# A change to a kernel

A Trainium2 kernel in Tile. Each change is traced through the code before it is run; then its result is given, and at the end why.

## The inputs

From the reference program:

~~~python
D_MODEL = 1024
BATCH = 1
SEQ = 512
DEPTH = 2
EPS = 1e-6
NEG_INF = -1e30
FORCED_SCORE = 1e9
NSA_HEADS = 8
NSA_KV_GROUPS = 2
NSA_HEAD_DIM = 64
CMP_BLOCK = 32
CMP_STRIDE = 16
CMP_HIDDEN = 256
SEL_BLOCK = 64
SEL_TOP_N = 16
WINDOW = 512
NSA_Q_BLOCK = 64
MLA_HEADS = 8
MLA_Q_RANK = 256
MLA_KV_RANK = 128
MLA_NOPE_DIM = 64
MLA_ROPE_DIM = 32
MLA_V_DIM = 64
ROPE_THETA = 10000.0
ATTN_Q_BLOCK = 128
REL_BUCKETS = 32
REL_MAX_DIST = 128
CONV_WIDTH = 3
D_FF = 2816
N_EXPERTS = 8
TOP_K = 2
D_FF_EXPERT = 1408
MOE_ROW_BLOCK = 256
NSA_Q_W = NSA_HEADS * NSA_HEAD_DIM
NSA_KV_W = NSA_KV_GROUPS * NSA_HEAD_DIM
NSA_GATE_W = NSA_HEADS * 3
EVEN_IN_SIZES = (NSA_Q_W,) + (NSA_KV_W,) * 6 + (NSA_GATE_W, MLA_Q_RANK, MLA_KV_RANK, MLA_ROPE_DIM)
EVEN_IN_W = sum(EVEN_IN_SIZES)
MIX_OUT_W = NSA_HEADS * NSA_HEAD_DIM + MLA_HEADS * MLA_V_DIM
kernel_name = 'hybrid_nsa_mla_shortconv_moe'
~~~

The reference program's inputs, by name, type and shape:

~~~text
x: float32 [1, 512, 1024]
rel_bias: float32 [32, 8]
ev_mix_norm: float32 [1, 1024]
ev_w_in: float32 [1, 1024, 1720]
nsa_q_norm: float32 [1, 64]
nsa_k_norm: float32 [1, 3, 64]
nsa_cmp_pos: float32 [1, 2, 32, 64]
nsa_cmp_w1: float32 [1, 2, 2048, 256]
nsa_cmp_w2: float32 [1, 2, 256, 64]
mla_cq_norm: float32 [1, 256]
mla_ckv_norm: float32 [1, 128]
mla_w_uq: float32 [1, 256, 768]
mla_w_ukv: float32 [1, 128, 1024]
mla_q_norm: float32 [1, 96]
mla_k_norm: float32 [1, 96]
ev_w_out: float32 [1, 1024, 1024]
ev_ffn_norm: float32 [1, 1024]
ffn_w_gate: float32 [1, 1024, 2816]
ffn_w_up: float32 [1, 1024, 2816]
ffn_w_down: float32 [1, 2816, 1024]
od_mix_norm: float32 [1, 1024]
od_w_in: float32 [1, 1024, 3072]
conv_w: float32 [1, 3, 1024]
od_w_out: float32 [1, 1024, 1024]
od_ffn_norm: float32 [1, 1024]
moe_w_router: float32 [1, 1024, 8]
moe_b_router: float32 [1, 8]
moe_w_gate: float32 [1, 8, 1024, 1408]
moe_w_up: float32 [1, 8, 1024, 1408]
moe_w_down: float32 [1, 8, 1408, 1024]
~~~

## The kernel

This version passes the check below. Parts that the changes do not touch are left out, as marked.

~~~python
import math
from contextlib import ExitStack
from itertools import count
import numpy as np
import concourse.bass as bass
import concourse.tile as tile
from concourse import mybir
from concourse.bass import ds
from concourse.masks import make_identity
from concourse._compat import with_exitstack
F32 = mybir.dt.float32
F32R = mybir.dt.float32r
# ... lines 13 to 15 left out
OP = mybir.AluOpType
AX = mybir.AxisListType
PSUM = bass.MemoryType.PSUM
DRAM = bass.MemoryType.DRAM
ET = mybir.EngineType
T = 512
D = 1024
NT = T // 128
KD = D // 128
# ... lines 25 to 27 left out
EPS = 1e-6
BIG = 1e30
FF = 2816
NF = FF // 128
E = 8
FE = 1408
NFE = FE // 128
XT = 32
AHEAD = 2
# ... lines 37 to 42 stand in the diff
CW = 2048
PW = 1024
IN_GROUPS = ((0, 512), (512, 512), (1024, 256), (1280, 440))
MOE_GROUPS = ((0, 512), (512, 512), (1024, 384))
DN_BLOCKS = ((0, 4), (4, 4), (8, 3))
def ffn_order():
    order, waiting = [], []
    for f in range(NF):
        order.append(("up", f))
        if f % 2 == 1:
            if waiting:
                order.append(("down", waiting.pop(0)))
            if f % 4 == 1:
                waiting.append((0, 2) if f == 1 else (f - 3, 4))
    return order + [("down", w) for w in waiting]
FFN_ORDER = ffn_order()
def _kblocks(w, n):
    k = w.shape[0] // 128
    return np.ascontiguousarray(w.reshape(k, 128, n).transpose(1, 0, 2)).reshape(-1)
def _pair(ws):
    return np.concatenate([_kblocks(w, w.shape[1]).reshape(128, -1) for w in ws], axis=1).reshape(-1)
def lay_out(i):
# ... lines 65 to 67 left out
    a["w_ev_in"] = np.concatenate([_kblocks(w[kb * 512:(kb + 1) * 512, c:c + n], n)
                                   for c, n in IN_GROUPS for kb in range(2)])
    w = f["nsa_cmp_w1"][0]
    a["w_cmp1"] = np.concatenate([_kblocks(w[s, kb * 1024:(kb + 1) * 1024], 256)
                                  for s in range(2) for kb in range(2)])
# ... lines 73 to 78 left out
    a["w_ev_out"] = np.concatenate([_kblocks(w[kb * 512:(kb + 1) * 512, c:c + 512], 512)
                                    for kb in range(2) for c in (0, 512)])
    w = f["od_w_out"][0]
    a["w_od_out"] = np.concatenate([_kblocks(w[kb * 512:(kb + 1) * 512, c:c + 512], 512)
                                    for c in (0, 512) for kb in range(2)])
    col = lambda w, j: w[:, j * 128:(j + 1) * 128]
    g, u = f["ffn_w_gate"][0], f["ffn_w_up"][0]
    a["w_gu"] = np.concatenate([_pair([col(g, j), col(u, j)]) for j in range(NF)])
    w = [col(f["od_w_in"][0], b * KD + j) for j in range(KD) for b in (1, 2, 0)]
    a["w_od_in"] = np.concatenate([_pair(w[j:j + 2]) for j in range(0, 3 * KD, 2)])
    w = f["ffn_w_down"][0]
    a["w_down"] = np.concatenate([_kblocks(w[r:r + 256], D) for r in range(0, FF, 256)])
    for name, src in (("w_eg", "moe_w_gate"), ("w_eu", "moe_w_up")):
        w = f[src][0]
        a[name] = np.stack([np.concatenate([_kblocks(w[e, kb * 512:(kb + 1) * 512, c:c + n], n)
                                            for c, n in MOE_GROUPS for kb in range(2)]) for e in range(E)])
# ... lines 95 to 105 left out
    pp[:, PP_CONV:PP_CONV + 24] = f["conv_w"][0].reshape(3, KD, 128).transpose(2, 1, 0).reshape(128, 24)
    pp[:, PP_WR:PP_WR + 64] = f["moe_w_router"][0].reshape(KD, 128, E).transpose(1, 0, 2).reshape(128, 64)
# ... lines 108 to 114 left out
PP_GQ, PP_GK, PP_CQ, PP_CKV, PP_MQ, PP_MK, PP_POS, PP_CONV, PP_WR = 0, 1, 4, 6, 7, 8, 9, 41, 65
# ... lines 116 to 153 left out
class Buf:
    def __init__(self, region, shape, dtype):
        self.region, self.shape, self.dtype = region, shape, dtype
        self.log, self.tile, self.before, self.over = [], None, None, False
        self.last, region.last = region.last, self
    def start(self):
        if self.before is None:
            last = self.last
# ... lines 162 to 165 left out
    def __call__(self):
        if self.tile is None:
            self.tile = self.region.pool.tile(self.shape, self.dtype, name=self.region.tag, tag=self.region.tag, bufs=1)
# ... lines 169 to 173 left out
    def touch(self, op, part, write):
        assert not self.over, self.region.tag
        deps = set(self.start())
        deps.update(o for o, p, w in self.log if (w or write) and (p is None or part is None or p == part))
        self.log.append((op, part, write))
        return deps
class View:
    def __init__(self, buf, part, cut):
        self.buf, self.part, self.cut = buf, part, cut
# ... lines 183 to 186 left out
class Region:
    def __init__(self, pool, tag):
        self.pool, self.tag, self.last = pool, tag, None
    def buf(self, shape, dtype=F32):
        return Buf(self, shape, dtype)
class Ring:
    def __init__(self, *regions):
        self.regions, self.n = regions, 0
    def buf(self, shape, dtype=F32):
        self.n += 1
        return self.regions[(self.n - 1) % len(self.regions)].buf(shape, dtype)
class Plan:
    RATE = {"PE": (0.01, 2400.0), "ACT": (0.052, 1200.0), "DVE": (0.069, 960.0), "POOL": (0.15, 476.0),
            "DMA": (0.0, 720.0)}
    WAIT = {("PE", "PE"): 0.06, ("ACT", "ACT"): 0.04, ("DVE", "DVE"): 0.13, ("POOL", "POOL"): 0.1,
            ("PE", "ACT"): 0.2, ("PE", "DVE"): 0.2, ("ACT", "PE"): 0.28, ("DVE", "PE"): 0.25,
            ("ACT", "DVE"): 0.14, ("DVE", "ACT"): 0.12, ("ACT", "POOL"): 0.16, ("DVE", "POOL"): 0.16,
            ("POOL", "ACT"): 0.07, ("POOL", "DVE"): 0.06}
    def __init__(self):
        self.ops = []
    def add(self, engine, n, issue, reads=(), writes=()):
        fixed, rate = self.RATE[engine]
        op = len(self.ops)
        deps = set()
        for bufs, write in ((reads, False), (writes, True)):
            for b in bufs:
                buf, part = b if isinstance(b, tuple) else (b, None)
                deps |= buf.touch(op, part, write)
        deps.discard(op)
        self.ops.append((engine, fixed + n / rate, issue, deps))
    def run(self):
        n = len(self.ops)
        after = [[] for _ in range(n)]
        for j, (_, _, _, deps) in enumerate(self.ops):
            for d in deps:
                after[d].append(j)
        engine = [o[0] for o in self.ops]
        wait = lambda d, j: 2.0 if engine[d] == "DMA" else self.WAIT.get((engine[d], engine[j]), 0.2)
# ... lines 225 to 229 left out
        free = dict.fromkeys(self.RATE, 0.0)
# ... lines 231 to 234 left out
        for _ in range(n):
            start, _, j = min((max(free[e], ready[j]), -rest[j], j) for e in can for j in can[e])
            e, cost, issue, _ = self.ops[j]
            can[e].remove(j)
            free[e] = start + cost
            issue()
            for a in after[j]:
                left[a] -= 1
                ready[a] = max(ready[a], free[e] + wait(j, a))
                if not left[a]:
                    can[self.ops[a][0]].add(a)
class Weights:
    def __init__(self, nc):
        self.nc = nc
        self.chunks, self.raw, self.pieces = [], {}, []
        self.raw_free, self.part_free = [], []
        self.loaded = self.ready = self.used = 0
    def room(self, pool, raw, parts):
        self.raw_free += [(pool, f"{pool.name}r{i}") for i in range(raw)]
        self.part_free += [(pool, f"{pool.name}p{i}") for i in range(parts)]
    def add(self, src, offset, *shapes, keep=False):
        m = sum(k * n for k, n in shapes)
        at = 0
        for k, n in shapes:
            self.add_part(src, offset, m, at, k, n, keep)
            at += k * n
        return offset + 128 * m
# ... lines 262 to 267 stand in the diff
                ap, m = self.chunks[self.loaded]
                pool, tag = slot = self.raw_free.pop(0)
                t = pool.tile([128, PW], F32, name=tag, tag=tag, bufs=1)
                self.nc.sync.dma_start(t[:, :m], ap)
                self.raw[self.loaded] = t, slot
                self.loaded += 1
            elif (pieces and self.ready < len(self.pieces) and self.pieces[self.ready].chunk in self.raw
                  and self.part_free):
                pieces -= 1
                p = self.pieces[self.ready]
                self.ready += 1
# ... lines 279 to 284 stand in the diff
                self.nc.vector.tensor_tensor(p.t[:, 1, :m], src, p.t[:, 0, :m].bitcast(F32), op=OP.subtract)
                if p.keep:
                    p.raw, p.raw_slot = self.raw.pop(p.chunk)
                else:
                    self.raw_free.append(self.raw.pop(p.chunk)[1])
            else:
                return
    def use(self):
        while self.ready <= self.used:
            before = self.ready
            self.pump(1)
            assert self.ready > before
        self.used += 1
        return self.pieces[self.used - 1]
    def done(self, *pieces, splits=99):
        self.part_free += [p.slot for p in pieces]
        self.pump(splits)
    def let_go(self, *pieces):
        self.raw_free += [p.raw_slot for p in pieces]
        self.pump(0)
    def resume(self, chunks, ahead):
        self.loaded, self.ready = chunks, self.used
        self.used -= ahead
        held = [p.slot[1] for p in self.pieces[self.used:self.ready]]
# ... lines 309 to 321 stand in the diff
        for _ in range(halves):
            self.grow()
    def grow(self):
        for u, v in (("h", self.h), ("l", self.l)):
            tag = f"{self.tag}{len(v)}{u}"
            v.append(self.pool.tile([128, 4, T], F32R, name=tag, tag=tag, bufs=1))
    @classmethod
    def of(cls, h, l):
        a = cls.__new__(cls)
        a.h, a.l = h, l
        return a
    def hi(self, k, s):
        return self.h[k // 4][:, k % 4, s]
    def lo(self, k, s):
        return self.l[k // 4][:, k % 4, s]
@with_exitstack
def kernel_body(ctx: ExitStack, tc: tile.TileContext, A, out, stop=None):
    nc = tc.nc
    PE, DVE, ACT, POOL = nc.tensor, nc.vector, nc.scalar, nc.gpsimd
    ctx.enter_context(tc.manual_schedule())
    cst = ctx.enter_context(tc.tile_pool(name="cst", bufs=1))
    small = ctx.enter_context(tc.tile_pool(name="small", bufs=2))
    dram = ctx.enter_context(tc.tile_pool(name="scratch", bufs=1, space=DRAM))
    lx = ctx.enter_context(ExitStack())
    act = lx.enter_context(tc.tile_pool(name="act", bufs=1))
# ... lines 347 to 350 left out
    def bcast(row, n, off=0):
        return bass.AP(tensor=row.tensor, offset=row.offset + off, ap=[[0, 128], [1, n]])
    def load_gain(n):
        nc.sync.dma_start(gain, bcast(A["gains"], D, n * D))
# ... lines 355 to 358 left out
    POOL.memset(mhalf, -0.5)
    W = Weights(nc)
    wx = ctx.enter_context(ExitStack())
    def weight_room(name, raw, parts):
        W.room(wx.enter_context(tc.tile_pool(name=name, bufs=1, side="right")), raw, parts)
    weight_room("wa", 0, 3)
    def add_pairs(src, off, times, k, n):
        for _ in range(times):
            for half in range(2):
                W.add_part(src, off, 2 * k * n, half * k * n, k, n)
            off += 128 * 2 * k * n
    for s in MIX_ORDER:
        if s in range(4):
            c, n = IN_GROUPS[s]
            add_pairs(A["w_ev_in"], D * c, 2, 2, n)
        elif s in ("c0", "c1"):
            add_pairs(A["w_cmp1"], 128 * 4096 * int(s[1]), 2, 4, 256)
        elif s == "c2":
            W.add(A["w_cmp2"], 0, (4, DH))
        elif s in ("lq0", "lq1"):
            W.add(A["w_uq"], 128 * 768 * int(s[2]), (2, 384))
        elif s == "lkv":
            W.add(A["w_ukv"], 0, (1, 1024))
    add_pairs(A["w_ev_out"], 0, 4, 2, 512)
# ... lines 383 to 389 stand in the diff
    off = 0
    for _ in range(3 * KD // 2):
        off = W.add(A["w_od_in"], off, (KD, 128), (KD, 128))
    off = 0
    for _ in range(4):
        off = W.add(A["w_od_out"], off, (2, 512), (2, 512))
    ng, nd = D * FE, FE * D
    for e in range(E):
        off = e * ng
        for _, n in MOE_GROUPS:
            for a in ("w_eg", "w_eu"):
                W.add(A[a], off, (2, n), (2, n), keep=True)
                W.add(A[a], off + 128 * 4 * n, (2, n), (2, n), keep=True)
            off += 128 * 8 * n
        off = e * nd
        for c in range(2):
            for _, n in DN_BLOCKS:
                off = W.add(A["w_ed"], off, (2, 512), (n - 2, 512), keep=True)
    def mm3(o, lh, ll, rh, rl, start, stop):
        PE.matmul(o, lh, rh, start=start, stop=False)
        PE.matmul(o, lh, rl, start=False, stop=False)
        PE.matmul(o, ll, rh, start=False, stop=stop)
    def split(hi, lo, src):
        ACT.copy(hi, src)
        DVE.tensor_tensor(lo, src, hi.bitcast(F32), op=OP.subtract)
    def rsqrt_mean(dst, ss, n):
        p, m = ss.shape[0], ss.shape[1]
        DVE.tensor_scalar(dst, ss, 1.0 / n, EPS, op0=OP.mult, op1=OP.add)
        POOL.tensor_tensor(dst, dst, mhalf[:p, :m], op=OP.pow)
    def normer(xT, tile_of, psum, tag, kept=lambda i, xn: None):
        xs, sums, halves, factors = {}, {}, {}, {}
        left, right = slice(0, D // 2), slice(D // 2, D)
        def early(i):
            xn = xs[i] = tile_of()
            ss = halves[i] = work.tile([128, 1], F32, name="sh")
            ACT.activation(xn[:, left], x[i][:, left], AF.Square, accum_out=ss)
            DVE.tensor_scalar(ss, ss, D * EPS, None, op0=OP.add)
        def squares(i):
            ss = sums[i] = small.tile([128, 1], F32, name="ss")
            if i in halves:
                ACT.activation(xs[i][:, right], x[i][:, right], AF.Square, accum_out=ss)
# ... lines 431 to 433 left out
        def factor(i):
            rs = factors[i] = small.tile([128, 1], F32, name="rs")
            if i in halves:
                DVE.tensor_scalar(rs, sums[i], halves[i], 1.0 / D, op0=OP.add, op1=OP.mult)
                POOL.tensor_tensor(rs, rs, mhalf[:, :1], op=OP.pow)
            else:
                rsqrt_mean(rs, sums[i], D)
        def scale(i):
            for s in (left, right) if i in halves else (slice(0, D),):
# ... lines 443 to 448 left out
        def transpose(i):
            xn = xs.pop(i)
            for b in range(2):
                pt = psum.tile([128, 4, 128], F32, name="pt", tag=tag)
                for j in range(4):
                    PE.transpose(pt[:, j], xn[:, (4 * b + j) * 128:(4 * b + j + 1) * 128], ident)
                split(xT.h[b][:, :, i * 128:(i + 1) * 128], xT.l[b][:, :, i * 128:(i + 1) * 128], pt)
# ... lines 456 to 459 left out
    with ExitStack() as l0:
        plan = Plan()
        op = plan.add
        mix = l0.enter_context(tc.tile_pool(name="mix", bufs=1))
        bank = l0.enter_context(tc.tile_pool(name="bank", bufs=1, space=PSUM))
# ... lines 465 to 477 left out
        def halves(hi, lo, src, n, dst, reads, scale=None):
            if scale is None:
                op("ACT", n, lambda: ACT.copy(hi(), src()), reads, dst[:1])
                op("DVE", n, lambda: DVE.tensor_tensor(lo(), src(), hi().bitcast(F32), op=OP.subtract),
                   [*reads, dst[0]], dst[1:])
            else:
                op("ACT", n + 110, lambda: ACT.activation(hi(), src(), AF.Copy, scale=scale()), reads, dst[:1])
                op("DVE", n + 60, lambda: DVE.scalar_tensor_tensor(lo(), src(), scale(), hi().bitcast(F32), op0=OP.mult,
                                                              op1=OP.subtract), [*reads, dst[0]], dst[1:])
        def factors(buf, rs, ss, n, width):
            op("DVE", n, lambda: DVE.tensor_scalar(rs(), ss(), 1.0 / width, EPS, op0=OP.mult, op1=OP.add), (), [buf])
            op("POOL", 70 + 78 * n, lambda: POOL.tensor_tensor(rs(), rs(), mhalf[:rs().shape[0], :n], op=OP.pow), (), [buf])
        chunk_bufs = {}
        def take():
            j = W.used
            W.used += 1
            p = W.pieces[j]
            if p.chunk not in chunk_bufs:
                ap, size = W.chunks[p.chunk]
                raw = chunk_bufs[p.chunk] = raws.buf([128, PW])
                op("DMA", size, lambda: nc.sync.dma_start(raw()[:, :size], ap), (), [raw])
            raw = chunk_bufs[p.chunk]
            part = parts.buf([128, 2, PW], F32R)
            m = p.k * p.n
            p.slot = (part.region.pool, part.region.tag)
            src = lambda: raw()[:, p.at:p.at + m]
            def high():
                p.t = part()
                ACT.copy(p.t[:, 0, :m], src())
            op("ACT", m + 50, high, [raw], [part])
            op("DVE", m, lambda: DVE.tensor_tensor(p.t[:, 1, :m], src(), p.t[:, 0, :m].bitcast(F32), op=OP.subtract),
# ... lines 509 to 561 left out
            op("DVE", D + 60, lambda: DVE.scalar_tensor_tensor(xn(), x(), rs(), gb(), op0=OP.mult, op1=OP.mult),
               [x, sm, gb], [xn])
# ... lines 564 to 566 left out
                def transpose(b=b, pt=pt):
                    for j in range(4):
                        PE.transpose(pt()[:, j], xn()[:, (4 * b + j) * 128:(4 * b + j + 1) * 128], ident)
# ... lines 570 to 587 left out
        def project(gi, evac):
            n = IN_GROUPS[gi][1]
            pos = [early_u.buf([128, 512]) for _ in range(NT)]
            for kb in range(4):
                p, part = take()
                for i in range(NT):
                    def go(i=i, kb=kb, p=p):
                        s = slice(i * 128, (i + 1) * 128)
                        for k in range(2):
                            a = 2 * kb + k
                            mm3(pos[i]()[:, :n], Xh[a // 4]()[:, a % 4, s], Xl[a // 4]()[:, a % 4, s], p.hi(k), p.lo(k),
                                a == 0, a == KD - 1)
# ... lines 600 to 607 left out
            op("DVE", n * width, lambda: DVE.tensor_reduce(ss(), sq()[:, :n * width].rearrange("p (n d) -> p n d", d=width),
                                                           axis=AX.X, op=OP.add), [sq], [sm])
# ... lines 610 to 613 left out
            op("DVE", 512, lambda: DVE.tensor_tensor(qn()[:, i].rearrange("p (h d) -> p h d", d=DH),
                                                     p().rearrange("p (h d) -> p h d", d=DH),
                                                     rs()[:, :, None].to_broadcast([128, 8, DH]), op=OP.mult),
               [p, sm], [qn[i]])
# ... lines 618 to 641 left out
            op("DVE", 1, lambda: DVE.tensor_scalar(sm()[:, 1:2], sm()[:, 1:2], 2.0, None, op0=OP.mult), (), [sm])
# ... lines 643 to 647 left out
            op("DVE", 24, lambda: DVE.tensor_scalar(gates()[:, i], gates()[:, i], 1.0, None, op0=OP.add), (), [gates[i]])
# ... lines 649 to 651 left out
        op("DVE", 1, lambda: DVE.tensor_scalar(gq8, pp[:, PP_GQ:PP_GQ + 1], DH ** -0.5, None, op0=OP.mult), [consts], [gq8b])
        def transposes(reads, src, n=128, ring=early_t):
            pt = ring.buf([128, T])
            def go():
                for i in range(NT):
                    PE.transpose(pt()[:n, i * 128:(i + 1) * 128], src(i), ident)
# ... lines 658 to 665 left out
                op("DVE", 570, lambda s=s, o=o, t=t: DVE.scalar_tensor_tensor(
                    t()[o], pt()[s], gq8[s], t()[s].bitcast(F32), op0=OP.mult, op1=OP.subtract), [pt, gq8b, t[0]], [t[1]])
# ... lines 668 to 683 left out
                    op("DVE", 256, lambda g=g, hf=hf, c=c, n=n, pos=pos: DVE.tensor_tensor(
                        c()[:, :, g, :n], CT()[:, :, g, hf:], pos[:, :, None].to_broadcast([128, 8, n]), op=OP.add),
                       [CT], [c[g]])
        def compress(s):
            pb = early_t.buf([128, 512])
            p = lambda: pb()[:64, :256]
            for q in range(4):
                w, part = take_whole()
                c = CD[s][q // 2]
                def go(q=q, w=w, c=c):
                    for k in range(4):
                        PE.matmul(p(), c()[:, 4 * (q % 2) + k].rearrange("p g c -> p (g c)"), w(k),
                                  start=q == 0 and k == 0, stop=q == 3 and k == 3)
# ... lines 697 to 699 left out
            op("DVE", 256, lambda: DVE.tensor_scalar(t(), t(), 0.044715, 1.0, op0=OP.mult, op1=OP.add), (), [t])
            op("DVE", 256, lambda: DVE.tensor_tensor(t(), p(), t(), op=OP.mult), [pb], [t])
            op("ACT", 256, lambda: ACT.activation(t(), t(), AF.Tanh, scale=math.sqrt(2.0 / math.pi)), (), [t])
            op("DVE", 256, lambda: DVE.tensor_scalar(t(), t(), 1.0, 0.5, op0=OP.add, op1=OP.mult), (), [t])
            op("DVE", 256, lambda: DVE.tensor_tensor(hc()[:, s], p(), t(), op=OP.mult), [pb, t], [hc[s]])
        def compress2():
            w, part = take()
            pcs = []
            for s in range(2):
# ... lines 709 to 716 left out
                def go(s=s, h=h, pc=pc):
                    for j in range(2):
                        mm3(pc()[:64], h()[:, 0, j], h()[:, 1, j], w.hi(2 * s + j), w.lo(2 * s + j), j == 0, j == 1)
# ... lines 720 to 727 left out
            op("DVE", 128, lambda: DVE.tensor_scalar(kc(), pk()[:64][:, None, :].to_broadcast([64, 2, DH]), rs(), None,
                                                     op0=OP.mult), [pk, sm], [t])
# ... lines 730 to 747 left out
                op("POOL", 64, lambda a=a, j=j, t=t, gg=gg: POOL.tensor_tensor(rt()[:, a, j], t, gg, op=OP.mult), [consts], [rt])
# ... lines 749 to 754 left out
                    op("POOL", n, lambda j=j, half=half: POOL.tensor_tensor(v(j), src(j), tabs(2 * half + j), op=OP.mult),
                       [*reads, rt], [t[j]])
                op("POOL", n, lambda half=half, o=o: POOL.tensor_tensor(dst(half), v(0), v(1), op=o), [t], writes)
# ... lines 758 to 773 left out
        def up_q(i, c, wq, part):
            pb, t, sm = early_u.buf([128, 512]), spare.buf([128, 512]), tiny.buf([128, 32])
            p4 = lambda: pb()[:, :384].rearrange("p (h d) -> p h d", d=96)
            raw = lambda: t()[:, 384:].rearrange("p (h d) -> p h d", d=32)
            ss, rs = lambda: sm()[:, :4], lambda: sm()[:, 4:8]
            s = slice(i * 128, (i + 1) * 128)
            def go():
                for k in range(2):
                    PE.matmul(pb()[:, :384], mq[k]()[:, s], wq(k), start=k == 0, stop=k == 1)
# ... lines 783 to 786 left out
            op("DVE", 384, lambda: DVE.tensor_reduce(ss(), t()[:, :384].rearrange("p (h d) -> p h d", d=96), axis=AX.X,
                                                     op=OP.add), [t["s"]], [sm])
            factors(sm, rs, ss, 4, 96)
            op("DVE", 256, lambda: DVE.tensor_tensor(q4()[:, :, :64], p4()[:, :, :64], rs()[:, :, None].to_broadcast(
                [128, 4, 64]), op=OP.mult), [pb, sm], [qm[i, c]])
            op("DVE", 128, lambda: DVE.tensor_tensor(raw(), p4()[:, :, 64:], rs()[:, :, None].to_broadcast([128, 4, 32]),
                                                     op=OP.mult), [pb, sm], [t["r"]])
# ... lines 794 to 808 left out
            op("DVE", 256, lambda: DVE.tensor_reduce(ss(), sq(), axis=AX.X, op=OP.add), [t], [sm])
            op("DVE", 4, lambda: DVE.tensor_scalar(ss(), ss(), krss()[:, i:i + 1], None, op0=OP.add), [krss], [sm])
            factors(sm, rs, ss, 4, 96)
            op("DVE", 256, lambda: DVE.tensor_tensor(k4()[:, :, :64], k4()[:, :, :64], rs()[:, :, None].to_broadcast(
                [128, 4, 64]), op=OP.mult), [sm], [km[i, c]])
            op("POOL", 128, lambda: POOL.tensor_tensor(k4()[:, :, 64:], krr()[:, i, None, :].to_broadcast([128, 4, 32]),
                                                       rs()[:, :, None].to_broadcast([128, 4, 32]), op=OP.mult),
               [krr, sm], [km[i, c]])
# ... lines 817 to 857 left out
            op("DVE", 256, lambda: DVE.tensor_tensor(t(), pb(), CB()[:, :, 24 - 8 * i:56 - 8 * i], op=OP.add), [pb, CB], [t])
            op("DVE", 256, lambda: DVE.tensor_reduce(m8(0), t(), axis=AX.X, op=OP.max), [t], [sm])
            op("POOL", 256, lambda: POOL.tensor_tensor(t(), t(), wide(0), op=OP.subtract), [sm], [t])
            op("ACT", 256, lambda: ACT.activation(t(), t(), AF.Exp), (), [t])
            op("DVE", 256, lambda: DVE.tensor_reduce(m8(1), t(), axis=AX.X, op=OP.add), [t], [sm])
            op("DVE", 8, lambda: DVE.reciprocal(m8(1), m8(1)), (), [sm])
            op("DVE", 8, lambda: DVE.tensor_tensor(m8(2), m8(1), gates()[:, i, 0:24:3], op=OP.mult), [gates], [sm])
            if i == 0:
                op("DVE", 8, lambda: DVE.tensor_scalar(m8(2), m8(2), cc[:, CC_VALID:CC_VALID + 1], None, op0=OP.mult),
                   (), [sm])
            op("POOL", 256, lambda: POOL.tensor_tensor(Pc[i % 2]()[:, :, :32], t(), wide(2), op=OP.mult), [t, sm], [Pc[i % 2]])
# ... lines 869 to 881 left out
                op("DVE", nk, lambda c=c, hh=hh, pb=pb, prob=prob: DVE.tensor_tensor_reduce(
                    out=prob(), in0=pb()[:, :nk], in1=TB[g]()[:, hh, T - nk:], op0=OP.add, op1=OP.min, scale=-1.0,
                    scalar=3e38, accum_out=ml(0)[:, c]), [pb, TB[g]], [P[hh], sm[hh]])
# ... lines 885 to 896 left out
        lows, sums = Ring(rs_[1]), Ring(rs_[2])
# ... lines 898 to 912 left out
        def values(P, i, g, b):
            for kt in range(-1 if b == 0 else 0, i + 1):
                pt, pp_ = Tt.buf([128, 4, 128]), split_bufs.buf([128, 2, 4, 128], F32R)
                def transpose(kt=kt, pt=pt):
                    for hh in range(4):
                        src = Pc[i % 2]()[:, 4 * g + hh] if kt < 0 else P()[:, hh, kt * 128:(kt + 1) * 128]
                        PE.transpose(pt()[:, hh], src, ident)
# ... lines 920 to 944 left out
        for n in range(len(items) + AHEAD):
            if n < len(items):
                if items[n][1:] == (0, 0):
                    cmp_scores(items[n][0])
                waiting.append(scores(*items[n]))
# ... lines 950 to 959 left out
        pair, sums = [], Ring(rv[0])
        S2, F2 = Ring(*banks[:2]), Ring(banks[2])
        def head_transposes(h, a):
            src, col = ((qm, PP_MQ), (km, PP_MK))[a]
# ... lines 964 to 1005 left out
                def transpose(kt=kt, pt=pt):
                    for i in range(kt, NT):
                        PE.transpose(pt()[:, i * 128:(i + 1) * 128], P()[:, i, kt * 128:(kt + 1) * 128], ident)
# ... lines 1009 to 1022 left out
        for h in range(H + 2):
            if h < H:
                waiting.append(latent_scores(h))
# ... lines 1026 to 1030 left out
        for c in range(2):
            ws = [take(), take()]
            for i in range(NT):
                p = F2.buf([128, 512])
                s = slice(i * 128, (i + 1) * 128)
                for kb in range(2):
                    def go(p=p, s=s, kb=kb, w=ws[kb][0]):
                        for k in range(2):
                            mm3(p(), oh[0]()[:, 2 * kb + k, s], ol[0]()[:, 2 * kb + k, s], w.hi(k), w.lo(k),
                                kb == 0 and k == 0, kb == 1 and k == 1)
# ... lines 1041 to 1052 left out
    psA = ctx.enter_context(tc.tile_pool(name="psA", bufs=4, space=PSUM))
    psB = ctx.enter_context(tc.tile_pool(name="psB", bufs=4, space=PSUM))
    lb = ctx.enter_context(ExitStack())
    bpool = lb.enter_context(tc.tile_pool(name="bpool", bufs=1))
    work = lb.enter_context(tc.tile_pool(name="work", bufs=1))
    row_tile = lambda: work.tile([128, D], F32, name="xn", tag="hT", bufs=6)
    def out_proj(y, blocks, mid, end, between=lambda: None):
        first, last = blocks[0], blocks[-1]
# ... lines 1061 to 1076 left out
        for i in range(NT):
            p = psB.tile([128, 512], F32, name="po", tag="g")
            for j, kb in enumerate(blocks):
                pair(p, kb, i, ws[j])
                if j == half - 1:
                    mid(i)
                if kb == last:
                    DVE.tensor_tensor(x[i][:, 512:], p, x[i][:, 512:], op=OP.add)
                    end(i)
                if i == NT - 1 and j < half:
                    W.done(ws[j], splits=0)
        W.done(*ws[half:], splits=0)
    def out_rest(y, norm, transpose):
        ws, ps = [], {}
        def part(i, n):
            if n == len(ws):
                ws.append(W.use())
            c, kb = divmod(n, 2)
            if kb == 0:
                ps[c, i] = (psA, psB)[c].tile([128, 512], F32, name="po", tag="pg"[c])
            s = slice(i * 128, (i + 1) * 128)
            for k in range(2):
                mm3(ps[c, i], y.hi(4 + 2 * kb + k, s), y.lo(4 + 2 * kb + k, s), ws[n].hi(k), ws[n].lo(k),
                    kb == 0 and k == 0, kb == 1 and k == 1)
            if kb == 1:
                cs = slice(512 * c, 512 * c + 512)
                DVE.tensor_tensor(x[i][:, cs], ps[c, i], x[i][:, cs], op=OP.add)
            if i == NT - 1:
                W.done(ws[n], splits=0)
# ... lines 1106 to 1140 left out
    xT = Act(bpool, "b")
    norm, transpose = normer(xT, row_tile, psA, "p")
# ... lines 1143 to 1148 left out
    hT = {}
    everything = slice(0, T)
    def product(p, w, s):
        for k in range(KD):
            mm3(p[:, s], w.hi(k), w.lo(k), xT.hi(k, s), xT.lo(k, s), k == 0, k == KD - 1)
    def first(n, late, finish):
        ws = []
        ps = [psB.tile([128, T], F32, name="pg", tag="g") for _ in range(n)]
        for half in range(2):
            for j in range(n):
                if half == 0:
                    ws.append(W.use())
                product(ps[j], ws[j], slice(256 * half, 256 * half + 256))
                if half == 0 and j in late:
                    late[j]()
                if half == 1:
                    W.done(ws[j])
                    if j in finish:
                        finish[j](ps)
        return ps
    def product_of_next():
        w = W.use()
        p = psB.tile([128, T], F32, name="pg", tag="g")
        product(p, w, everything)
# ... lines 1173 to 1179 stand in the diff
        split(hT[f][:, 0], hT[f][:, 1], sg)
    def ff_down(f0, nf, mid, end):
        ws = [W.use() for _ in range(nf)]
        for i in range(NT):
            s = slice(i * 128, (i + 1) * 128)
            ps = [psA.tile([128, 512], F32, name="pd", tag="p") for _ in range(2)]
            for f in range(nf):
                for c in range(2):
                    cs = slice(c * 512, c * 512 + 512)
                    mm3(ps[c], hT[f0 + f][:, 0, s], hT[f0 + f][:, 1, s], ws[f].hi(0, cs), ws[f].lo(0, cs),
                        f == 0, f == nf - 1)
                if f == nf // 2 - 1:
                    mid(i)
                if i == NT - 1 and f < nf // 2:
                    W.done(ws[f])
            for c in range(2):
                cs = slice(c * 512, c * 512 + 512)
                DVE.tensor_tensor(x[i][:, cs], ps[c], x[i][:, cs], op=OP.add)
            end(i)
# ... lines 1199 to 1206 stand in the diff
                if stop == 2:
                    ff_down(*f, nothing, dump)
                    return
                xT2 = Act(act, "a")
                norm, transpose = normer(xT2, row_tile, psA, "p")
                ff_down(*f, *handover(norm, transpose))
            else:
# ... lines 1214 to 1222 stand in the diff
    zs = [work.tile([128, T + 2], F32, name=f"z{j}") for j in range(2)]
    for z in zs:
# ... lines 1225 to 1231 stand in the diff
        w = [pp[:, PP_CONV + 3 * j + a:PP_CONV + 3 * j + a + 1] for a in range(3)]
        DVE.tensor_scalar(y, z[:, 2:], w[2], None, op0=OP.mult)
        for a in (1, 0):
            DVE.scalar_tensor_tensor(y, z[:, a:a + T], w[a], y, op0=OP.mult, op1=OP.add)
        DVE.tensor_tensor(y, pb, y, op=OP.mult)
        split(yT.hi(j, everything), yT.lo(j, everything), y)
    ready = first(4, {0: lambda: transpose(2), 2: lambda: transpose(3)}, {2: lambda ps: conv_tile(0, *ps[:3])})
    for j in range(1, KD):
        ps = [ready[3] if j == 1 else product_of_next()]
        ps += [product_of_next() for _ in range(2)]
# ... lines 1242 to 1244 left out
    nc.sync.dma_start(rest, A["rest"])
    idx = cst.tile([128, E, 2], I32, name="idx")
    pos = cst.tile([128, NT, E], F32, name="pos")
    wr = rt.tile([128, KD, 16], F32R, name="wr")
    wr32 = pp[:, PP_WR:PP_WR + 64].rearrange("p (k e) -> p k e", e=E)
    split(wr[:, :, :8], wr[:, :, 8:], wr32)
    lt = rt.tile([128, 2, 128], BF16, name="lt")
    POOL.tensor_copy(lt[:, 0], cc[:, CC_LT:CC_LT + 128])
    POOL.memset(lt[:, 1], 1.0)
    tok = rt.tile([128, NT, 2], BF16, name="tok")
    for i in range(NT):
        POOL.memset(tok[:, i, 0:1], 128.0 * i)
        POOL.tensor_copy(tok[:, i, 1:2], cc[:, CC_TOK:CC_TOK + 1])
# ... lines 1258 to 1275 left out
    rows2 = [act.tile([128, 2, D], F32, name=f"xr{j}", tag=t, bufs=1) for j, t in enumerate(("a0h", "a0l"))]
    xr = [rows2[i // 2][:, i % 2] for i in range(NT)]
    next_row = iter(xr)
    norm, _ = normer(None, lambda: next(next_row), psA, "p", keep_row)
    xl = act.tile([128, KD, 128], F32, name="xl", tag="a1h", bufs=1)
    oh0 = act.tile([128, NT, 128], F32, name="oh0", tag="a1l", bufs=1)
    cmp = work.tile([128, 2, NT, E, E], F32, name="cmp", tag="y", bufs=2)
    split_rows = {}
    pl = psB.tile([128, NT, 16], F32, name="pl", tag="g")
    def transpose(i):
        hl = split_rows[i] = [work.tile([128, KD, 128], F32R, name="hT", tag="hT", bufs=6) for _ in range(2)]
        for b in range(2):
            pt = psA.tile([128, 4, 128], F32, name="pt", tag="p")
            for j in range(4):
                k = 4 * b + j
                PE.transpose(pt[:, j], xr[i][:, k * 128:(k + 1) * 128], ident)
            split(hl[0][:, 4 * b:4 * b + 4], hl[1][:, 4 * b:4 * b + 4], pt)
    def logits(i):
        h, l = split_rows.pop(i)
        p = psB.tile([16, 128], F32, name="plT", tag="g")
        for k in range(KD):
            if k == 0:
                PE.matmul(p, wr[:, k], h[:, k], start=True, stop=False)
# ... lines 1299 to 1305 stand in the diff
        PE.transpose(pl[:, i], lT, ident[:16, :16])
    def gained(b):
        c = slice(512 * b, 512 * b + 512)
        DVE.tensor_tensor(xr[LAST][:, c], x[LAST][:, c], gain[:, c], op=OP.mult)
    def gained_transposes(b):
        pt = psA.tile([128, 4, 128], F32, name="pt", tag="p")
        for j in range(4):
            k = 4 * b + j
            PE.transpose(pt[:, j], xr[LAST][:, k * 128:(k + 1) * 128], ident)
        ACT.copy(xl[:, 4 * b:4 * b + 4], pt)
    def gained_logits(b):
        for k in range(4 * b, 4 * b + 4):
            PE.matmul(pl[:, LAST, :8], xl[:, k], wr32[:, k], start=k == 0, stop=k == KD - 1)
    sq = work.tile([128, D], F32, name="sq", tag="hT", bufs=6)
    sl = [work.tile([128, 1], F32, name=f"sl{b}") for b in range(2)]
    rl = work.tile([128, 1], F32, name="rl")
    def last_squares(b):
        c = slice(512 * b, 512 * b + 512)
        ACT.activation(sq[:, c], x[LAST][:, c], AF.Square, accum_out=sl[b])
    def warm(n):
        p = psA.tile([128, 256], F32, name="warm", tag="p")
        for _ in range(n):
# ... lines 1328 to 1333 left out
    def mid(i):
        if i == 1:
            gained_transposes(0)
        elif i == 2:
            transpose(0)
        elif i == 3:
# ... lines 1340 to 1351 left out
    DVE.tensor_scalar(rl, sl[1], sl[0], 1.0 / D, op0=OP.add, op1=OP.mult)
    POOL.tensor_tensor(rl, rl, mhalf[:, :1], op=OP.pow)
# ... lines 1354 to 1364 left out
    DVE.scalar_tensor_tensor(lg[:, LAST:], pl[:, LAST:, :8], rl, bias, op0=OP.mult, op1=OP.add)
# ... lines 1366 to 1374 left out
    bef = psB.tile([128, NT, E], F32, name="bef", tag="g")
# ... lines 1376 to 1378 left out
    pc = psB.tile([128, E], F32, name="pc", tag="g")
# ... lines 1380 to 1386 left out
    DVE.tensor_scalar(xr[LAST], xr[LAST], rl, None, op0=OP.mult)
    keep_row(LAST, xr[LAST])
    lb.close()
    xp = wx.enter_context(tc.tile_pool(name="xp", bufs=1, side="right"))
    xg_parts = lambda: tuple(xp.tile([128, KD, 128], F32R, name=f"xgT{u}") for u in "hl")
# ... lines 1392 to 1450 left out
    with ExitStack() as l0:
        mo = l0.enter_context(tc.tile_pool(name="mo", bufs=1))
        rows_of = lambda e, b, n=128: bass.IndirectOffsetOnAxis(ap=idx[:n, e, b:b + 1], axis=0)
        S = {}
# ... lines 1455 to 1489 left out
        def gate_up(e, j, between=None, after=None, early=None):
# ... lines 1491 to 1497 left out
            sg = mo.tile([128, 512], F32, name="sg", bufs=2)
# ... lines 1499 to 1536 left out
        def h_transposes(e, f0, nf):
            if f0 == 0:
                S["hT", e] = tuple(mo.tile([128, NFE, 128], F32R, name=f"hT{u}") for u in "hl")
# ... lines 1540 to 1566 left out
        def down(e, c, between=()):
            last = e == E - 1
# ... lines 1569 to 1613 left out
        for e in range(E):
            more = e + 1 < E
# ... lines 1616 to 1628 left out
            last = lambda: h_transposes(e, 8, 3)
# ... lines 1630 to 1634 left out
    with tc.If(most > 128 + XT):
        with ExitStack() as l0:
            fb = l0.enter_context(tc.tile_pool(name="fb", bufs=1))
# ... lines 1638 to 1650 left out
            with tc.For_i(0, 24, 1) as j:
# ... lines 1652 to 1654 left out
                with tc.If(have > least):
# ... lines 1656 to 1672 left out
                    def chunk(src, off, nk, n):
                        raw = fb.tile([128, CW], F32, name="raw", bufs=2)
                        hi, lo = (fb.tile([128, CW], F32R, name=f"w{u}", bufs=2) for u in "hl")
# ... lines 1676 to 1681 left out
                    for c0, n in MOE_GROUPS:
# ... lines 1683 to 1692 left out
                        sg = fb.tile([128, 512], F32, name="sg")
# ... lines 1694 to 1712 left out
def kernel(**inputs):
# ... lines 1714 to 1717 left out
    A = {k: nc.dram_tensor(k, v.shape, mybir.dt.from_np(v.dtype), kind="ExternalInput").ap() for k, v in arrays.items()}
# ... lines 1719 to 1723 left out
~~~

## The check

Each version is built for the chip and then run in the instruction-level simulator with its race detector on. The run must end, and the outputs must be finite and agree with the reference within bounds. A version can fail by a data race, a semaphore race, a deadlock, NaN or inf, wrong values, a read of memory that it has not written, or a refusal by the build. The simulator fills memory that was never written with NaN and refuses most reads of bytes that still belong to an earlier tile. Tile gives a tile its slot at its first write; tiles of one tag take their slots in the order in which the code first writes them, while other ready work may be reordered; a deadlock over slots is found when the kernel is built. The race detector takes semaphore waits and drains, with what follows from them, as order. Queue order serves between TensorE's matmuls and transposes, except in the row-tile case below; on another engine it does not order a compute instruction's write after an earlier compute instruction's read, whatever the distance. It also counts as data races, when nothing orders them, two engines on one PSUM bank and 32-partition quadrant, reads included; two matmuls from different row tiles of one tiling mode into one bank and quadrant; and two Pool instructions in which different Q7 cores both read or both write the same 16 partitions, the cores being counted from each operand's start partition. A wait on an engine's compute instruction covers its earlier compute instructions. Most reads of SBUF or PSUM bytes last written under another tensor's name are refused, padding included.

## Change 1, to the kernel above

~~~diff
--- before.py
+++ after.py
@@ -37,6 +37,7 @@
 PACE = 2
 GATE_UP_PACE = (1, 3, 2, 2)
 NTINY = 8
+SEVEN = tuple(range(3, NF, 2))
 MIX_ORDER = (1, 3, 0, "latent", "t0", "lq0", "c0", "lkv", "t1", "c1", "c2", "lq1", "k0", 2, "q", "k1")
 WHOLE_HEADS = 2
 WHOLE_TILES = 8
@@ -262,6 +263,12 @@
     def add_part(self, src, offset, row, at, k, n, keep=False):
         self.pieces.append(Piece(len(self.chunks), 0, k, n, keep))
         self.chunks.append((bass.AP(tensor=src.tensor, offset=src.offset + offset + at, ap=[[row, 128], [1, k * n]]), k * n))
+    def add_products(self, src, offset, scratch):
+        for m in range(2):
+            self.chunks.append((bass.AP(tensor=src.tensor, offset=src.offset + offset + m * PW,
+                                        ap=[[2 * PW, 128], [1, PW]]), PW))
+        self.pieces += Products(self.nc, len(self.chunks) - 2, scratch).pieces
+        return offset + 128 * 2 * PW
     def pump(self, pieces=99):
         while True:
             if self.loaded < len(self.chunks) and self.raw_free:
@@ -279,6 +286,11 @@
                 raw, raw_slot = self.raw[p.chunk]
                 pool, tag = p.slot = self.part_free.pop(0)
                 p.t = pool.tile([128, 2, PW], F32R, name=tag, tag=tag, bufs=1)
+                if p.group:
+                    free = p.group.split(p, *(self.raw[p.group.chunk + j][0] for j in range(2)))
+                    if free is not None:
+                        self.raw_free.append(self.raw[free][1])
+                    continue
                 m = p.k * p.n
                 src = raw[:, p.at:p.at + m]
                 self.nc.scalar.copy(p.t[:, 0, :m], src)
@@ -309,13 +321,36 @@
         self.part_free = [s for s in self.part_free if s[1] not in held]
 class Piece:
     def __init__(self, chunk, at, k, n, keep):
-        self.chunk, self.at, self.k, self.n, self.keep = chunk, at, k, n, keep
+        self.chunk, self.at, self.k, self.n, self.keep, self.group = chunk, at, k, n, keep, None
     def hi(self, k, cols=slice(None)):
         return self.t[:, 0, k * self.n:(k + 1) * self.n][:, cols]
     def lo(self, k, cols=slice(None)):
         return self.t[:, 1, k * self.n:(k + 1) * self.n][:, cols]
     def whole(self, k):
         return self.raw[:, k * self.n:(k + 1) * self.n]
+class Products:
+    def __init__(self, nc, chunk, scratch):
+        self.nc, self.chunk, self.scratch = nc, chunk, scratch
+        self.pieces = [Piece(chunk + 1, 0, k, 128, False) for k in (8, 8, 8, 4)]
+        for p in self.pieces:
+            p.group = self
+    def split(self, p, a, b):
+        h, nc, j = PW // 2, self.nc, self.pieces.index(p)
+        add = nc.vector.tensor_tensor
+        if j == 0:
+            s = self.scratch()
+            self.src = [a, s, b, a[:, h:]]
+        src = self.src[j]
+        m = src.shape[1]
+        nc.scalar.copy(p.t[:, 0, :m], src)
+        if j == 0:
+            add(s[:, h:], a[:, :h], b[:, :h], op=OP.subtract)
+            add(b[:, :h], b[:, :h], b[:, h:], op=OP.add)
+            add(s[:, :h], b[:, :h], a[:, :h], op=OP.subtract)
+        add(p.t[:, 1, :m], src, p.t[:, 0, :m].bitcast(F32), op=OP.subtract)
+        if j == 0:
+            add(a[:, h:], a[:, h:], s[:, :h], op=OP.subtract)
+        return {2: self.chunk + 1, 3: self.chunk}.get(j)
 class Act:
     def __init__(self, pool, tag, halves=2):
         self.pool, self.tag, self.h, self.l = pool, tag, [], []
@@ -383,7 +418,10 @@
     og = od = 0
     for do, f in FFN_ORDER:
         if do == "up":
-            og = W.add(A["w_gu"], og, (KD, 128), (KD, 128))
+            if f in SEVEN:
+                og = W.add_products(A["w_gu"], og, lambda: work.tile([128, PW], F32, name="sums", bufs=1))
+            else:
+                og = W.add(A["w_gu"], og, (KD, 128), (KD, 128))
         else:
             for _ in range(0, f[1], 2):
                 od = W.add(A["w_down"], od, (1, D), (1, D))
@@ -1173,7 +1211,7 @@
         W.done(w)
         return p
     def ff_tile(f, pg, pu):
-        sg = work.tile([128, T], F32, name="sg", bufs=2)
+        sg = work.tile([128, T], F32, name="sg", tag="R", bufs=2)
         hT[f] = work.tile([128, 2, T], F32R, name="hT", tag="hT", bufs=6)
         ACT.activation(sg, pg, AF.Silu)
         DVE.tensor_tensor(sg, pu, sg, op=OP.mult)
@@ -1199,8 +1237,67 @@
         W.done(*ws[nf // 2:], splits=0)
         for f in range(nf):
             del hT[f0 + f]
+    sums = [act.tile([128, 2, 4, T // 2], F32R, name=f"t{j + 1}", tag=t, bufs=1)
+            for j, t in enumerate(("a0h", "a0l", "a1h", "a1l"))]
+    tok2 = [slice(0, T // 2), slice(T // 2, T)]
+    class Half:
+        def __init__(self, kb, s):
+            self.hi = lambda k: xT.hi(4 * kb + k, tok2[s])
+            self.lo = lambda k: xT.lo(4 * kb + k, tok2[s])
+    class Sum:
+        def __init__(self, j):
+            self.hi = lambda k: sums[j - 1][:, 0, k]
+            self.lo = lambda k: sums[j - 1][:, 1, k]
+    whole = {}
+    def unsplit(s):
+        for kb in range(2):
+            w = whole[kb, s] = work.tile([128, 4, T // 2], F32, name="whole", tag="hT", bufs=6)
+            POOL.tensor_tensor(w, xT.h[kb][:, :, tok2[s]].bitcast(F32), xT.l[kb][:, :, tok2[s]].bitcast(F32), op=OP.add)
+    def right_sums():
+        t1, t3, t4, t2 = whole[0, 0], whole[0, 1], whole[1, 0], whole[1, 1]
+        for dst, a, b in ((t1, t3, t1), (t3, t2, t3), (t2, t2, t1), (t4, t4, t2)):
+            DVE.tensor_tensor(dst, a, b, op=OP.subtract)
+        for j, t in ((2, t2), (3, t3), (1, t1), (4, t4)):
+            split(sums[j - 1][:, 0], sums[j - 1][:, 1], t)
+    B11, B21, B22, T1, T2, T3, T4 = Half(0, 0), Half(1, 0), Half(1, 1), Sum(1), Sum(2), Sum(3), Sum(4)
+    def ff_products(f):
+        ab, e = (psB.tile([128, 2, T // 2], F32, name="pg", tag="g") for _ in range(2))
+        a, b, e = ab[:, 0], ab[:, 1], e[:, 0]
+        r = work.tile([128, 3, T // 2], F32, name="R", bufs=2)
+        hT[f] = work.tile([128, 2, T], F32R, name="hT", tag="hT", bufs=6)
+        def go(p, w, k0, right, start):
+            for k in range(4):
+                mm3(p, w.hi(k0 + k), w.lo(k0 + k), right.hi(k), right.lo(k), start and k == 0, k == 3)
+        def add(dst, x, y):
+            DVE.tensor_tensor(dst, x, y, op=OP.add)
+        w1 = W.use()
+        go(a, w1, 0, B11, True)
+        ACT.copy(r[:, 0], a)
+        go(b, w1, 4, B21, True)
+        W.done(w1)
+        w2 = W.use()
+        go(a, w2, 0, T2, False)
+        add(r[:, 0], b, r[:, 0])
+        ACT.copy(r[:, 1], a)
+        w3 = W.use()
+        go(e, w3, 0, T1, True)
+        ACT.copy(r[:, 2], e)
+        go(a, w2, 4, T3, False)
+        add(r[:, 2], a, r[:, 2])
+        W.done(w2)
+        w4 = W.use()
+        go(e, w4, 0, B22, False)
+        add(r[:, 1], e, r[:, 1])
+        ACT.activation(r[:, 0:2], r[:, 0:2], AF.Silu)
+        go(a, w3, 4, T4, False)
+        DVE.tensor_tensor(r[:, 0], a, r[:, 0], op=OP.mult)
+        DVE.tensor_tensor(r[:, 1], r[:, 2], r[:, 1], op=OP.mult)
+        two_of = lambda j: hT[f][:, j].rearrange("p (a t) -> p a t", a=2)
+        split(two_of(0), two_of(1), r[:, 0:2])
+        W.done(w4, w3)
     nothing = lambda i: None
-    late = {0: lambda: transpose(2), 1: lambda: transpose(3)}
+    unsplit(0)
+    late = {0: lambda: transpose(2), 1: lambda: transpose(3), 2: lambda: unsplit(1)}
     for n, (do, f) in enumerate(FFN_ORDER):
         if do == "down":
             if n == len(FFN_ORDER) - 1:
@@ -1214,9 +1311,13 @@
                 ff_down(*f, nothing, nothing)
         elif f == 0:
             first(4, late, {1: lambda ps: ff_tile(0, *ps[:2]), 3: lambda ps: ff_tile(1, *ps[2:])})
+        elif f in SEVEN:
+            ff_products(f)
         elif f > 1:
             pg = product_of_next()
             ff_tile(f, pg, product_of_next())
+            if f == 2:
+                right_sums()
     load_gain(3)
     xT = xT2
     yT = Act(bpool, "b")
@@ -1225,7 +1326,7 @@
         POOL.memset(z[:, :2], 0.0)
     def conv_tile(j, pc, pu, pb):
         z = zs[j % 2]
-        ct = work.tile([128, T], F32, name="sg", bufs=2)
+        ct = work.tile([128, T], F32, name="ct", tag="R", bufs=2)
         ACT.copy(ct, pc)
         DVE.tensor_tensor(z[:, 2:], pu, ct, op=OP.mult)
         y = work.tile([128, T], F32, name="y", bufs=2)
@@ -1299,7 +1400,7 @@
             PE.matmul(p[:8], wr[:, k, :8], l[:, k], start=False, stop=False)
             if k:
                 PE.matmul(p, wr[:, k], h[:, k], start=False, stop=k == KD - 1)
-        lT = work.tile([16, 128], F32, name="sg", bufs=2)
+        lT = work.tile([16, 128], F32, name="lT", tag="R", bufs=2)
         ACT.copy(lT, p)
         return lT
     def back(i, lT):
~~~

### Trace

1. Hunks in order.
   - Constant `SEVEN` = 3, 5, ..., 21.
   - `add_products` adds two 1024-wide chunks per f and four pieces.
   - `pump` gains a group branch that splits pieces into part slots and returns raw slots.
   - `Piece.group` and class `Products` are new, with scratch `sums` in `work`.
   - The weight list uses `add_products` for f in `SEVEN`.
   - `sg` in `ff_tile` moves to tag `R`.
   - New: `sums` tiles in `act` tags a0h to a1l, `whole` tiles on tag `hT`, `unsplit`, `right_sums`, `ff_products` (PSUM tag `g`, SBUF `R`), and an extra `late` entry.
   - The loop calls `ff_products` and `right_sums`.
   - `ct` and `lT` move to tag `R`.

2. Chunk indices. `_pair` lays each partition row out as gate (8 × 128 = 1024) and then up (1024), so the row step is 2048 = `2 * PW`. `offset + m * PW` therefore gives a = gate and b = up. The return of 128·2·1024 equals what `W.add` with two (8,128) shapes returns. With h = 512, a = A11|A12 and b = A21|A22. Closed.

3. Left-hand sums in `split` at j = 0.
   - The high copy of `a` comes first.
   - s[h:] = A11 − A21 = S3; b[:h] = A21 + A22 = S1; s[:h] = S1 − A11 = S2.
   - The low part of `a` is taken before `a[:, h:]` becomes A12 − S2 = S4.
   - Pieces: w1 = A11|A12, w2 = S2|S3, w3 = S1|A22, w4 = S4 (m = 512, k = 4).
   
   All of `s` is written before j = 1 reads it. Tile orders the in-place change of `a` behind both earlier reads.

4. Raw and part slots. Does a raw slot return too early? Piece j = 2 returns chunk+1 after the last read of `b`; j = 3 returns `chunk`. At j = 3 the stale handle of `b` is only passed, not accessed. Since `p.chunk` is chunk+1 and loading goes in order, `a` is loaded as well. Parts: w1 is done before w2 is taken, and w2 is done before w4, so at most w2 and w3, or w3 and w4, are held. Two live raws are needed; the other rooms are in left-out lines. No fault is visible.

5. `work` is used in a lambda evaluated at j = 0 of the first group. The attention phase's `take` does not call `pump`, and `work` is made before the output projections call `W.use`. Closed as far as printed.

6. Right-hand sums. `t1, t3, t4, t2` start as B11, B12, B21, B22. The loop gives T1 = B12 − B11, T3 = B22 − B12, T2 = B22 − T1, and t4 = B21 − T2, which is minus Winograd's T4. `unsplit(0)` reads tokens 0 to 255. `unsplit(1)` follows `transpose(2)` and `transpose(3)` in `late` (entries 0, 1, then 2), so tokens 256 to 511 are written. GpSimd touches SBUF only. The algebra closes.

7. Slots of tag `hT` (6 of 4 KiB). Each whole is 4·256·4 = 4096 bytes. Four wholes, hT[0] and hT[1] make six; hT[2] in `ff_tile(2)` is a seventh, while `right_sums()` stands after that call and `down (0, 2)` comes only after f = 3. Is this a deadlock? hT[2]'s first write, the ACT copy, must wait until a whole is released. The subtractions and splits of `right_sums` need no new `hT` tile and do not read hT[2]. They write `sums`, whose a0h to a1l slots had the earlier activations. Other ready work may be reordered, so they can run ahead and release the wholes. Strict code order would make it a cycle, and the body enters `tc.manual_schedule()`, whose effect is not printed. On the stated rule it resolves; some risk of a build deadlock remains.

8. Later `hT` use. At f = 3 the live tiles are hT[0..3]. From then on the count follows the old pattern of six at f = 7 (2 to 7). `xT2` takes the `a` tags only at the last down, after f = 21, so `sums` can be released. Closed.

9. Tag `R`, two slots of 3·256·4 = 3072 bytes. `sg`, `ct`, `lT` and `R` are each read only where written. r[:,0], r[:,1] and r[:,2] get ACT copies before their first reads. Growth is 2 KiB, plus 4 KiB for the scratch; the total cannot be formed from the printed lines.

10. Arithmetic intended in `ff_products`.
    - a: P1 = A11·B11; b: P2 = A12·B21; then a += S2·T2, giving U2 = P1 + P6.
    - r0 = P1 + P2 = C11, and r1 = copy of U2.
    - e = S1·T1 = P5, copied to r2; a += S3·T3 gives U3, and r2 = C22.
    - e += S4·B22, so r1 = C12; a += A22·t4 gives C21.
    
    Gate rows get Silu, and up rows multiply them. As algebra this is right, provided that a keeps P1 when P6 is added.

11. PSUM banks of those groups. `ab` is [128, 2, 256] fp32 = 2048 bytes, one bank; a is columns 0 to 255 and b columns 256 to 511. e lies in a separate tile and hence another bank. Can two open groups share the first bank? The sequence on TensorE:
    - `go(a, w1, 0, B11, True)`: the first matmul clears the bank's bits, then 12 matmuls set those of columns 0 to 255.
    - `go(b, w1, 4, B21, True)`: `start and k == 0` is true, so its first matmul clears the bits again.
    - `go(a, w2, 0, T2, False)`: `start` is false throughout.

12. The Trainium skill's PSUM page states that a first matmul clears the written-bits over the whole 2 KiB bank on the quadrants it writes, whichever columns it covers, and that the earlier group's next matmul without that flag overwrites its partial sum, with no error. All outputs here have 128 partitions, so all four quadrants are cleared. After b's start, the bits of columns 0 to 255 are 0 and only those of 256 to 511 are set again.

13. Consequence by hand, f = 3. The first `mm3` matmul of the T2 group (k = 0, hi·hi) finds clear bits in a's columns and overwrites P1. The remaining 11 accumulate. a is then P6, not P1 + P6. The ACT copy of P1 into r0 occurred beforehand, so C11 remains right. r1 lacks P1, so C12 is wrong. The S3·T3 and A22·T4 groups find bits set and add, so U3, C22 and C21 also lack P1.

14. Does another line restore P1? `add(r[:, 0], b, r[:, 0])` goes to r0 only, and r1 and r2 receive only copies of a and e plus sums from PSUM. Nothing restores it. e's `start=True` affects its own bank, and by the written-bits alone its later group needs no new start, so by the PSUM page's rule P5 + P3 is kept. The loss repeats for all ten f in `SEVEN`, three quarters of each of those hidden tiles.

15. Bank conflicts. ACT reads a while TensorE starts b in the same bank. Both are one Tile tensor, and Tile serializes two engines on one bank within a tensor, so this costs time only. Each DVE instruction has at most one PSUM input. No race.

16. Unwritten data. Every column read from `ab` and `e[:, 0]` was written by a matmul; the unused half of `e` is not read. The overwritten sums are finite, so no NaN arises from them.

17. Weighing. The certain fault is the loss of P1 through b's start flag in a's bank, on every schedule, in ten of 22 FFN tiles. It is far above rounding. The possible fault met earlier is the seventh `hT` tile of step 7, which reordering should resolve. The forecast is finite, wrong output values, with a build deadlock as the lesser possibility.

Verdict before the run: it gives wrong values (chance of passing: 3 in 100).

### Result

The version deadlocked.

~~~text
DeadlockException: Deadlock detected!
Tile hT_3976 (needed by I-3979, InstTensorCopy from kernel.py::451) is waiting for a slot of tag 'hT' (without tag= or offset=, a tile's tag is its name) of pool 'work' (bufs=6); all of that tag's slots are held by hT_3846, hT_3910, whole_3640, whole_3642, whole_3748, whole_3750.
Tile wbr5_4025 (needed by I-4026, InstDMACopy from kernel.py::278) is waiting for a slot of tag 'wbr5' (without tag= or offset=, a tile's tag is its name) of pool 'wb' (bufs=1); all of that tag's slots are held by wbr5_3803.
If the tiles on a line above must be live at the same time, raise bufs= for their tag or give some of them another tag.
  line 1821, in kernel: with tile.TileContext(nc) as tc:
~~~

## Why change 1 failed

Another version passed the same check. Against the failing version:

~~~diff
--- before.py
+++ after.py
@@ -443,10 +443,9 @@
         for c in range(2):
             for _, n in DN_BLOCKS:
                 off = W.add(A["w_ed"], off, (2, 512), (n - 2, 512), keep=True)
-    def mm3(o, lh, ll, rh, rl, start, stop):
-        PE.matmul(o, lh, rh, start=start, stop=False)
-        PE.matmul(o, lh, rl, start=False, stop=False)
-        PE.matmul(o, ll, rh, start=False, stop=stop)
+    def mm3(o, lh, ll, rh, rl, start, stop, more=False):
+        for x, y, first, last in ((lh, rh, start, False), (lh, rl, False, False), (ll, rh, False, stop)):
+            PE.matmul(o, x, y, start=first, stop=last, skip_group_check=more)
     def split(hi, lo, src):
         ACT.copy(hi, src)
         DVE.tensor_tensor(lo, src, hi.bitcast(F32), op=OP.subtract)
@@ -1261,13 +1260,13 @@
             split(sums[j - 1][:, 0], sums[j - 1][:, 1], t)
     B11, B21, B22, T1, T2, T3, T4 = Half(0, 0), Half(1, 0), Half(1, 1), Sum(1), Sum(2), Sum(3), Sum(4)
     def ff_products(f):
-        ab, e = (psB.tile([128, 2, T // 2], F32, name="pg", tag="g") for _ in range(2))
-        a, b, e = ab[:, 0], ab[:, 1], e[:, 0]
+        a, be = (psB.tile([128, 2, T // 2], F32, name="pg", tag="g") for _ in range(2))
+        a, b, e = a[:, 0], be[:, 0], be[:, 1]
         r = work.tile([128, 3, T // 2], F32, name="R", bufs=2)
         hT[f] = work.tile([128, 2, T], F32R, name="hT", tag="hT", bufs=6)
         def go(p, w, k0, right, start):
             for k in range(4):
-                mm3(p, w.hi(k0 + k), w.lo(k0 + k), right.hi(k), right.lo(k), start and k == 0, k == 3)
+                mm3(p, w.hi(k0 + k), w.lo(k0 + k), right.hi(k), right.lo(k), start and k == 0, k == 3, more=not start)
         def add(dst, x, y):
             DVE.tensor_tensor(dst, x, y, op=OP.add)
         w1 = W.use()
@@ -1315,9 +1314,9 @@
             ff_products(f)
         elif f > 1:
             pg = product_of_next()
-            ff_tile(f, pg, product_of_next())
             if f == 2:
                 right_sums()
+            ff_tile(f, pg, product_of_next())
     load_gain(3)
     xT = xT2
     yT = Act(bpool, "b")
~~~

The message puts the stop at tag `hT` of pool `work`: six slots, held by `hT_3846`, `hT_3910` (likely `hT[0]` and `hT[1]`) and four `whole` tiles. `hT_3976`, needed by `I-3979`, an InstTensorCopy, is likely `hT[2]`, first written by the ACT copy of `split(hT[f][:, 0], hT[f][:, 1], sg)`.

2 + 4 = 6, so this is a seventh tile. The wholes are last read in `right_sums()`, which stands after `ff_tile(f, pg, product_of_next())` for f = 2. The other two holders are read by `down (0, 2)`, which `FFN_ORDER` puts after f = 3. Every release thus stands behind the waiting write. The kernel enters `tc.manual_schedule()`, and the message shows that the readers which would release those slots were not brought forward.

The `wbr5` line is likely a consequence: `wbr5_4025` waits for a slot held by `wbr5_3803`, while the split work that releases raw chunks stands behind the stalled order.

The repair puts `right_sums()` before `ff_tile`. The wholes' last readers then precede the first write of `hT[2]`, so a slot comes free. That cures the cycle; `bufs=6` is unchanged. The deciding rule is slot release in the issued order, from the code and the message.

On a chip. The build stops while the instructions are being ordered, so no program exists and nothing reaches a chip.

The trace in hindsight. Step 7 counted the seven tiles and the late releases correctly, then closed on "they can run ahead and release the wholes". It quoted `tc.manual_schedule()` but assumed reordering anyway. The printed order showed the cycle: the ACT copy and DVE subtraction of `hT[2]` precede those of `right_sums()`, and all six holders have their last readers later. The "some risk" of step 7, which step 17 made "the lesser possibility", should have been the first finding, being met at build.

Steps 11 to 14 are a second fault, sound by the Trainium skill's PSUM page: b's start clears the bits of a's columns in the shared bank, so S2·T2 overwrites P1. It is not run here, as the build stopped earlier. The passing version lacks it: a has its own tile, and b and e share `be`. There e's start comes after b's twelve matmuls, and clears bits, not data, with no later add into b. One count in step 14 is too low: three of the four product blocks lack P1, but the right C11 is multiplied by the wrong C21, so the whole of each such hidden tile would be wrong, not three quarters of it.

To carry over. When temporary tiles borrow a tag under `tc.manual_schedule()`, count the live tiles at each first write in code order, and require a holder's last reader to stand before the write that needs its slot if it is on that write's engine or stands behind work that depends on the write.
